# A change to a kernel

A Trainium2 kernel in raw Bass. Each change is traced through the code before it is run; then its result is given, and at the end why.

## The inputs

From the reference program:

~~~python
D_MODEL = 1024
BATCH = 1
SEQ = 1024
DEPTH = 2
CHUNK = 64
N_A = DEPTH // 2
N_B = DEPTH - N_A
HEAD_DIM = 64
H_A = D_MODEL // HEAD_DIM
D_ATT = H_A * HEAD_DIM
Q_BLOCK = 128
H_B = D_MODEL // HEAD_DIM
KV_B = 4
GROUP_B = H_B // KV_B
WINDOW = 128
N_WIN_CHUNKS = WINDOW // CHUNK
D_FF = 2816
CONV_W = 3
EPS = 1e-6
NEG = -1e30
kernel_name = "yoco_fox_swa_sink_convffn_adaln"
_drawn_inputs = setup_inputs
def setup_inputs(seed: int = 0) -> dict:
    key = jax.random.key(seed)
    ks = jax.random.split(key, 24)
    D = D_MODEL
    nrm = jax.random.normal
    f32 = jnp.float32
    return {
        "x": nrm(ks[0], (BATCH, SEQ, D), f32),
        "c": nrm(ks[1], (BATCH, D), f32),
        "ada_w": nrm(ks[2], (DEPTH, D, 6 * D), f32) * (0.5 * D ** -0.5),
        "ada_b": nrm(ks[3], (DEPTH, 6 * D), f32) * 0.02,
        "norm1_g": 1.0 + 0.02 * nrm(ks[4], (DEPTH, D), f32),
        "norm2_g": 1.0 + 0.02 * nrm(ks[5], (DEPTH, D), f32),
        "a_w_in": nrm(ks[6], (N_A, D, 3 * D_ATT + H_A), f32) * D ** -0.5,
        "a_b_f": 2.0 + 0.5 * nrm(ks[7], (N_A, H_A), f32),
        "a_w_o": nrm(ks[8], (N_A, D_ATT, D), f32) * D_ATT ** -0.5,
        "kv_ada_w": nrm(ks[9], (D, 2 * D), f32) * (0.5 * D ** -0.5),
        "kv_ada_b": nrm(ks[10], (2 * D,), f32) * 0.02,
        "kv_norm_g": 1.0 + 0.02 * nrm(ks[11], (D,), f32),
        "kv_w": nrm(ks[12], (D, 2 * KV_B * HEAD_DIM), f32) * D ** -0.5,
        "b_w_q": nrm(ks[13], (N_B, D, H_B * HEAD_DIM), f32) * D ** -0.5,
        "b_sinks": nrm(ks[14], (N_B, H_B), f32),
        "b_w_o": nrm(ks[15], (N_B, H_B * HEAD_DIM, D), f32) * (H_B * HEAD_DIM) ** -0.5,
        "ffn_w_up": nrm(ks[16], (DEPTH, D, 2 * D_FF), f32) * D ** -0.5,
        "ffn_conv_w": nrm(ks[17], (DEPTH, CONV_W, 2 * D_FF), f32) * CONV_W ** -0.5,
        "ffn_conv_b": nrm(ks[18], (DEPTH, 2 * D_FF), f32) * 0.02,
        "ffn_w_down": nrm(ks[19], (DEPTH, D_FF, D), f32) * D_FF ** -0.5,
        "final_g": 1.0 + 0.02 * nrm(ks[20], (D,), f32),
    }
def setup_inputs(seed=0):
    import zlib
    import numpy as np
    out = dict(_drawn_inputs(seed))
    spreads = {}
    factors = {'norm1_g': 8.0,
     'norm2_g': 6.618,
     'kv_ada_b': 8.0,
     'kv_norm_g': 8.0,
     'b_sinks': 4.38,
     'ffn_conv_b': 7.198,
     'final_g': 2.937}
    for name, (base, spread) in spreads.items():
        noise = np.random.default_rng([zlib.crc32(name.encode()), seed]).standard_normal(out[name].shape)
        drawn = base * np.exp(spread * noise) if base else spread * noise
        out[name] = __import__('jax').numpy.asarray(drawn.astype(out[name].dtype))
    for name, factor in factors.items():
        out[name] = (out[name] * factor).astype(out[name].dtype)
    return out
~~~

## The kernel

This version passes the check below. Parts that the changes do not touch are left out, as marked.

~~~python
from contextlib import ExitStack
import numpy as np
import concourse.bass as bass
from concourse import mybir
F32 = mybir.dt.float32
F32R = mybir.dt.float32r
ALU = mybir.AluOpType
ACT = mybir.ActivationFunctionType
P = 128
D = 1024
S = 1024
HALF = 512
KT = D // P
HD = 64
NH = D // HD
# ... lines 16 to 19 left out
NG = 4
# ... lines 21 to 32 left out
SPL = 3
# ... lines 34 to 36 left out
G_N1, G_N2, G_KV, G_FIN = 0, 16, 32, 40
TASKS = [(0, kb) for kb in range(4)] + [(1, kb) for kb in range(8)]
NT = len(TASKS)
LAG = 3
# ... lines 41 to 56 stand in the diff
PAIRS_BEHIND = [6, 7]
OUT_BEHIND = [6]
HEADS_SPLITS = {22: 0, 24: 1, 26: 2, 28: 3, 30: 4, 32: 5, 42: 6}
LOAD_6 = 34
X_EARLY = {28: 0, 30: 1}
ADA_EARLY = 27
CB_EARLY = 34
ROWS_EARLY = (38, 40, 43, 45)
OUT_A_BESIDE = {25: (0,), 28: (1,), 31: (2,), 34: (3,), 37: (4,), 40: (5,), 44: (6,)}
PAIRS = FT
NORMAL = 2
PRODUCTS = [("A11", "B11", 3), ("A12", "B21", 0), ("S1", "T1", 1), ("S2", "T2", 3), ("S4", "B22", 1),
            ("A22", "T4", 2), ("S3", "T3", 3)]
T_AT = {"T1": 0, "T3": 1, "T2": 2, "T4": 3}
BLOCKS = 4 * NORMAL + 9 * (PAIRS - NORMAL) + 4
# ... lines 72 to 106 left out
def maxima_at(counts, at):
    a = sum(counts[:at])
    return range(a, a + counts[at])
def task_span(t):
    c, kb = TASKS[t]
    lo = max(kb * P, c * HALF)
    return lo, (c + 1) * HALF - lo
def qk_part(n):
    return (n % 2, n // 2) if n < 4 else (n % 4 // 2, n % 2)
def qk_pos(n):
# ... lines 117 to 134 stand in the diff
            stair, alibi, out_t):
    ctx = ExitStack()
    with ctx:
        base = (nc.sbuf_base + 63) // 64 * 64
        K_ = 1024
        def at(name, shape, dt, kb):
            return nc.alloc_sbuf_tensor_at(name, shape, dt, offset=base + int(kb * K_))
        def sem(name):
            return ctx.enter_context(nc.semaphore(name))
        H = at("H", [P, KT, 2, S], F32R, 0)
# ... lines 145 to 149 left out
        w_spl = at("w_spl", [P, SPL, 2, 1024], F32R, 104)
# ... lines 151 to 154 left out
        V = at("V", [P, KT, 2, 6, HD], F32R, 160)
# ... lines 156 to 234 left out
        def bank(i, lo=0, hi=HALF):
            return BK[i // 4][:, i % 4, lo:hi]
        def pair(i):
# ... lines 238 to 245 left out
        w_ready = sem("w_ready")
        w_used = sem("w_used")
# ... lines 248 to 278 left out
        qk_ps = sem("qk_ps")
        qk_hi = sem("qk_hi")
        qk_lo = sem("qk_lo")
        v_ps = sem("v_ps")
        v_hi = sem("v_hi")
        v_lo = sem("v_lo")
        m_ps = sem("m_ps")
        s_read = sem("s_read")
# ... lines 287 to 293 left out
        pv_ps = sem("pv_ps")
# ... lines 295 to 385 left out
        def _(sp):
            def load(pos, u, free):
                if free is not None:
                    sp.wait_ge(w_ready, free)
                sp.dma_start(w_raw[:, u % RAW, :], w_stream[pos]).then_inc(raw_in[u % RAW], 16)
# ... lines 391 to 396 left out
            for kt in range(KT):
                sp.dma_start(ada_raw0[:, kt], ada_t.rearrange("b p k -> p b k")[:, kt:kt + 9:8]).then_inc(ada0_in[kt], 16)
                if kt == 4:
                    load(2, 2, 1)
            def store_x(h):
                for j in range(4):
                    sp.wait_ge(dn_ev, 80 + 8 * h + 2 * j + 2)
                    sp.dma_start(dX.rearrange("k p s -> p k s")[:, 2 * j:2 * j + 2, half_of(h)],
                                 X[:, 2 * j:2 * j + 2, half_of(h)]).then_inc(x_out[h], 16)
            for pos in range(3, W_TILES):
                if pos in (W_KV + 2, W_KV + 3):
                    store_x(pos - W_KV - 2)
                if pos == W_KV + 3:
                    sp.dma_start(bias_s[:], alibi).then_inc(bias_in, 16)
                if pos == W_OUT_A + 4:
                    for pr in range(KT - 2):
                        if pr == 0:
                            sp.wait_ge(qk_ps, 8 * NG)
                        for e in range(2):
                            sp.wait_ge(o_out[e], 16 * (pr + 1))
                        sp.dma_start(Hf[:, pr, 1], dO[pr]).then_inc(o_in[pr], 16)
                layer = sum(pos - RAW >= w0 for w0 in W_FFN) - 1
                if layer >= 0 and pos - RAW < W_FFN[layer] + 3 * FT:
                    sp.wait_ge(b_ready, BLOCKS * layer + last_block_of(pos - RAW - W_FFN[layer]) + 1)
# ... lines 421 to 423 left out
            for h in range(2):
                for kt in range(KT):
                    sp.wait_ge(y_done, 8 * h + kt + 1)
                    sp.dma_start(out_t[kt, :, half_of(h)], Y[:, kt, half_of(h)]).then_inc(y_out, 16)
            sp.wait_ge(y_out, 16 * 16)
        @block.gpsimd
        def _(pool):
            def split(pos, u, raw_value, free):
                pool.wait_ge(raw_in[u % RAW], raw_value)
                if free is not None:
                    pool.wait_ge(w_used, free)
# ... lines 435 to 446 left out
                last.then_inc(w_ready, 1)
            def split_vg(pos):
# ... lines 449 to 454 left out
                last.then_inc(w_ready, 1)
# ... lines 456 to 459 left out
            pool.wait_ge(v_ps, 8)
            split(3, 3, 16 * 2, 1)
            split(4, 4, 16 * 3, 2)
            pool.wait_ge(w_ready, 5)
# ... lines 464 to 471 left out
            pool.memset(V[:, :, :, 1, :].bitcast(F32), 1.0).then_inc(rows_set, 1)
            pool.wait_ge(rows_set, 5)
            pool.memset(V[:, :, :, 4, :].bitcast(F32), 0.0).then_inc(rows_set, 1)
# ... lines 475 to 483 left out
            def ffn(layer):
# ... lines 485 to 497 left out
                for p in range(NORMAL):
                    halves = [(0, 0), (1, 0), (0, 1), (1, 1)] if p == 0 else [(0, 0), (0, 1), (1, 0), (1, 1)]
                    for i, (gv, half) in enumerate(halves):
                        b, t = 4 * p + i, 2 * p + gv
                        raw(t)
                        if b < 6:
                            pool.wait_ge(w_used, tile_order(w0) - SPL + b // 2 + 1)
# ... lines 505 to 543 left out
            def add_squares(n, m, h):
                pool.wait_ge(sq_done, SQ_0[n] + 8 * h + m + 1)
                first = ss[:, half_of(h)]
                if m == 1:
                    first = sq_at(n, 0, h)
# ... lines 549 to 570 left out
        def _(pe):
            def product(dst, stat, mov, ks=range(KT), release=0):
                for k in ks:
                    for a, b in ((0, 0), (0, 1), (1, 0)):
                        last = pe.matmul(dst, stat(k, a), mov(k, b), start=(k == 0 and a + b == 0),
                                         stop=(k == KT - 1 and a == 1))
                        if release:
                            last.then_inc(w_used, release)
                            release = 0
                return last
            def h_cols(lo, n):
                return lambda k, part: H[:, k, part, lo:lo + n]
            def w_tile(u):
                return lambda k, part: w_spl[:, u % SPL, part, k * P:k * P + P]
# ... lines 585 to 604 left out
            pe.wait_ge(w_ready, 2)
            pe.wait_ge(vg_in, 1)
            for k in range(KT):
                pe.wait_ge(h_lo, k + 1)
                for tt in range(8):
                    for a, b in ((0, 0), (0, 1), (1, 0)):
                        last = pe.matmul(bank(tt, 0, 272), H[:, k, a, tt * P:tt * P + P], wvg[:, k, b, :],
                                         start=(k == 0 and a + b == 0), stop=(k == KT - 1 and a == 1))
                        if k + tt + a + b == 0:
                            last.then_inc(w_used, 2)
                    if k == KT - 1:
                        last.then_inc(v_ps, 1)
# ... lines 617 to 624 stand in the diff
                        pe.wait_ge(v_lo, n + 1)
                    pe.wait_ge(w_ready, pos + 1)
                last = product(bank(4 + n if n < 4 else 6 + n % 2), w_tile(pos), h_cols(hh * HALF, HALF), [k],
                               release=release)
                if k == KT - 1:
                    last.then_inc(qk_ps, 1)
# ... lines 631 to 633 left out
            pe.wait_ge(v_lo, 8)
# ... lines 635 to 641 left out
            pe.wait_ge(z_v, 6)
            for i in range(8):
                last = pe.transpose(bank(i // 4, i % 4 * P, i % 4 * P + P)[0:16], negFT[:, i, :], id_f[:])
# ... lines 645 to 667 stand in the diff
                    pe.wait_ge(qk_lo, 4 + c // 2)
                if h and c in (0, 8):
                    pe.wait_ge(qk_lo, 8 if h == 1 else 2 * (4 * (h // 2) + (2 if c == 0 else 3)) + e + 1)
                if c == 0:
                    if h:
                        pe.wait_ge(m_rows, h)
                    else:
                        pe.wait_ge(z_v, 7)
                elif c == 1:
                    if h:
                        pe.wait_ge(s_read, NM * h)
                else:
                    pe.wait_ge(s_read, NM * h + c - 1)
                i, half = MAXIMA[c]
                k0 = half * HALF
                n = min(HALF, (i + 1) * P - k0)
                diagonal = half == i // 4
                last = pe.matmul(bank(c % 2, 0, n), QS[pp][:, e, i * P:i * P + P], KS[pp][:, e, k0:k0 + n],
                                 start=True, stop=True)
                if diagonal:
                    last = pe.matmul(bank(c % 2, n - P, n), id_r[:], mask_r[:], start=False, stop=True,
                                     skip_group_check=True)
                last.then_inc(m_ps, 1)
            def turn_max(h):
                pe.wait_ge(nm_done, 3 * h + 3)
                pe.transpose(bank(0, 0, P)[0:16], nmx[h % 2][:], id_f[:]).then_inc(mt_ps, 1)
            def score(g, T):
                h, t = 4 * g + T // NT, T % NT
                pp, e, n_task = h // 2 % 2, h % 2, 4 * NT * g + T
                c, kb = TASKS[t]
# ... lines 698 to 701 left out
                    pe.wait_ge(rows_set, 6)
                if n_task >= 2:
                    pe.wait_ge(p_exp, n_task - 1)
# ... lines 705 to 712 stand in the diff
                diagonal = kb >= 4 * c
                last = pe.matmul(bank(b, 0, n), KL[pp][:, e, kb * P:kb * P + P], QM[pp][:, e, lo:lo + n],
                                 start=False, stop=True)
# ... lines 716 to 719 left out
            def value(g, T):
                h, t = 4 * g + T // NT, T % NT
                hl, n_task = T // NT, 4 * NT * g + T
                c, kb = TASKS[t]
# ... lines 724 to 731 stand in the diff
                e = hl % 2
                high = V[:, kb, hl // 2, e:e + 2, :].rearrange("p a b -> p (a b)")
                low = V[:, kb, hl // 2, 3 + e:5 + e, :].rearrange("p a b -> p (a b)")
                slot = n_task % NP
                pe.matmul(dst, high, PH[slot][:, 0:n], start=(kb == 0), stop=False, skip_group_check=True)
                pe.matmul(dst, low, PH[slot][:, 0:n], start=False, stop=False, skip_group_check=True)
                pe.matmul(dst, high, PL[slot][:, 0:n], start=False, stop=(kb >= 4 * c),
                          skip_group_check=True).then_inc(pv_ps, 1)
            def out_step(layer, m, k, release=0):
                for hh in range(2):
                    last = product(bank(4 + 2 * ((m + 1) % 2) + hh), w_tile([W_OUT_A, W_OUT_B][layer] + m),
# ... lines 743 to 745 left out
            def out_first(layer, ks):
                for k in ks:
                    if k == 0:
                        pe.wait_ge(w_ready, tile_order([W_OUT_A, W_OUT_B][layer]) + 1)
                        if layer:
                            pe.wait_ge(qB_lo, 16)
                        else:
                            pe.wait_ge(qk_lo, 64)
                    pe.wait_ge(o_lo, 8 * layer + k + 1)
                    out_step(layer, 0, k, int(k == 0) * layer)
            for c in range(NM):
                maximum(0, c)
                if c < 4:
                    qk_step(3, 2 * c, int(c == 0))
                    qk_step(3, 2 * c + 1)
                else:
                    for i in (2 * c - 8, 2 * c - 7):
# ... lines 763 to 788 stand in the diff
                value(NG - 1, T)
            def out_tile(layer, m):
                pe.wait_ge(w_ready, tile_order([W_OUT_A, W_OUT_B][layer] + m) + 1)
# ... lines 792 to 795 left out
            def out_last(layer):
                for h in range(2):
                    for m in (LAST, LAST + 1):
                        if h == 0:
                            pe.wait_ge(w_ready, tile_order([W_OUT_A, W_OUT_B][layer] + m) + 1)
                            pe.wait_ge(wo_ev, 10 * layer + m - 1)
                        for k in range(KT):
                            last = product(bank(4 + 2 * ((m + 1) % 2) + h), w_tile([W_OUT_A, W_OUT_B][layer] + m),
# ... lines 804 to 808 left out
            def out_two(layer, ks):
                out_first(layer, ks)
                pe.wait_ge(w_ready, tile_order([W_OUT_A, W_OUT_B][layer] + 1) + 1)
                if layer:
                    pe.wait_ge(o_addB, 64)
                else:
                    pe.wait_ge(p_exp, NT * NH)
# ... lines 816 to 819 left out
            def ffn(layer):
# ... lines 821 to 834 left out
                def first_pair():
                    for h in range(2):
                        for k in range(KT):
# ... lines 838 to 840 left out
                            for gv in range(2):
                                for x, y in ((0, 0), (0, 1), (1, 0)):
# ... lines 843 to 846 left out
                                    if h + k + gv + x + y == 0:
                                        last.then_inc(w_used, 1)
# ... lines 849 to 942 left out
            pe.wait_ge(w_ready, tile_order(W_KV) + 1)
            for h in range(2):
                for kv, k in [(0, 0), (0, 1), (1, 0), (1, 1)] + [(i % 2, i // 2) for i in range(4, 2 * KT)]:
                    if kv == 0:
                        pe.wait_ge(h_lo, H_0[2] + 8 * h + k + 1)
                    if h + k == 0 and kv:
                        pe.wait_ge(w_ready, tile_order(W_KV + 1) + 1)
# ... lines 950 to 1041 left out
        def _(act):
# ... lines 1043 to 1047 left out
            def vg_high(pos):
                act.wait_ge(raw_in[pos], 16)
                nc.scalar.activation(wvg[:, 4 * pos:4 * pos + 4, 0, 0:256], w_raw[:, pos, :].rearrange("p (k n) -> p k n", n=256),
                                     ACT.Copy).then_inc(w_hi, 1)
# ... lines 1052 to 1074 left out
            def first_root():
                logs()
                act.wait_ge(sum_ps, 8)
                nc.scalar.activation(rstd[:], pair(0), ACT.Ln, bias=eps_s[:], scale=1.0 / D).then_inc(rt_done, 1)
# ... lines 1079 to 1086 left out
            def modulate(hn, used=None):
                sh = MODS[hn][2]
                for k in range(KT):
# ... lines 1090 to 1099 left out
                    nc.scalar.activation(H[:, k, 0], src, ACT.Identity, scale=a, bias=b).then_inc(h_hi, 1)
                    if hn == 0 and k == 5:
                        act.wait_ge(raw_in[0], 32)
                        nc.scalar.activation(w_spl[:, 2, 0], w_raw[:, 0], ACT.Copy).then_inc(w_hi, 1)
# ... lines 1104 to 1151 left out
            nc.scalar.activation(wvg[:, :, 0, 256:272], wf_raw[:], ACT.Copy).then_inc(const_r, 1)
            modulate(0)
            def load_negf(h):
                act.dma_start(negF[:, h % 2, :], dF[h:h + 1, :].partition_broadcast(P)[:, 0, :]
                              ).then_inc(nf_in[h % 2], 16)
# ... lines 1157 to 1163 left out
            def qk_high(n, e):
                pp, (is_k, hh) = n // 4 % 2, qk_part(n)
                act.wait_ge(qk_ps, n + 1)
                rows = bank(4 + n if n < 4 else 6 + n % 2)[64 * e:64 * e + 64]
                cols = slice(hh * HALF, hh * HALF + HALF)
                if is_k:
                    nc.scalar.activation(KS[pp][64:128, e, cols], rows, ACT.Copy)
                    nc.scalar.activation(KS[pp][0:64, e, cols], rows, ACT.Copy).then_inc(qk_hi, 1)
# ... lines 1172 to 1183 stand in the diff
                c, kb = TASKS[T % NT]
                n = task_span(T % NT)[1]
                act.wait_ge(s_ps, n_task + 1)
                if n_task >= NP:
                    act.wait_ge(pv_ps, n_task - NP + 1)
                nc.scalar.activation(PF[n_task % NP][:, 0:n], bank(4 + n_task % 2, 0, n), ACT.Exp,
                                     bias=negFT[:, kb, h:h + 1]).then_inc(p_exp, 1)
            def high_task(g, T):
                n_task = 4 * NT * g + T
                n = task_span(T % NT)[1]
                act.wait_ge(p_exp, n_task + 1)
                nc.scalar.activation(PH[n_task % NP][:, 0:n], PF[n_task % NP][:, 0:n], ACT.Copy).then_inc(p_hi, 1)
            def log_sums(chunk):
                h, c = chunk // 2, chunk % 2
                act.wait_ge(pv_ps, NT * h + 4 + 8 * c)
                if chunk >= 2:
                    act.wait_ge(o_add, chunk - 1)
                e = h % 2
                nc.scalar.activation(rec[64 * c:64 * c + 64, :], bank(2 + chunk % 2)[64 - 64 * e:128 - 64 * e],
                                     ACT.Ln).then_inc(o_ln, 1)
            def inverse_sums(chunk):
                c = chunk % 2
                act.wait_ge(o_ln, chunk + 1)
                nc.scalar.activation(rec[64 * c:64 * c + 64, :], rec[64 * c:64 * c + 64, :], ACT.Exp,
                                     scale=-1.0).then_inc(o_rec, 1)
            def send_head(h):
                act.wait_ge(o_add, 2 * (h + 1))
# ... lines 1211 to 1217 stand in the diff
                    if step == LAG + 2:
                        inverse_sums(chunk)
                    if step == LAG + 5 and chunk % 2 and chunk < 2 * 14:
                        send_head(chunk // 2)
            def load_x(j):
                act.dma_start(X[:, 2 * j:2 * j + 2], x_t.rearrange("k p s -> p k s")[
# ... lines 1224 to 1237 stand in the diff
            act.wait_ge(z_v, 7)
            act.dma_start(dF, nF16[:]).then_inc(f_out, 16)
            act.wait_ge(f_out, 16)
            load_negf(0)
            load_negf(1)
            for n in (2, 3, 4, 5):
# ... lines 1244 to 1257 stand in the diff
                    high_task(g, T)
                    for n in qk_done(g, T):
# ... lines 1260 to 1272 stand in the diff
                        if T == ADA_EARLY:
                            load_ada(0)
                        if T in X_EARLY:
# ... lines 1276 to 1280 left out
                        if T == CB_EARLY:
                            act.wait_ge(s_read, NM * (NH - 1))
                            act.dma_start(cbO[:], dC[0:1, :].partition_broadcast(P)[:, 0, :]).then_inc(cbo_in, 16)
            act.wait_ge(o_add, 31)
            nc.scalar.activation(H[:, 7, 0, 0:HALF], O_st[:, 0:HALF], ACT.Copy)
            log_sums(31)
            inverse_sums(31)
            act.wait_ge(o_add, 32)
            nc.scalar.activation(H[:, 7, 0, HALF:S], O_st[:, HALF:S], ACT.Copy).then_inc(o_hi, 1)
            act.wait_ge(pv_ps, NT * NH)
# ... lines 1291 to 1298 left out
            def ffn(layer):
                n0, d0 = BLOCKS * layer, 96 * layer
                def t_high(kk, which):
                    act.wait_ge(tt_f, 12 * layer + 3 * kk + (1 if which == 0 else 3))
                    nc.scalar.activation(TB[:, kk, 0, 2 * which:2 * which + 2, :], (T13, T24)[which][:],
                                         ACT.Copy).then_inc(tt_hi, 1)
                def block_high(p, i):
# ... lines 1306 to 1321 left out
                    nc.scalar.activation(block_at(layer, b, 0), src, ACT.Copy).then_inc(b_hi, 1)
# ... lines 1323 to 1327 left out
                def u_copy_of(p, i, dst, b, sums):
# ... lines 1329 to 1331 left out
                    nc.scalar.activation(dst[:], bank(b), ACT.Copy).then_inc(u_copy, 1)
# ... lines 1333 to 1343 left out
                def high(it, s):
# ... lines 1345 to 1349 left out
                    nc.scalar.activation(hid_at(it, s, 0), cV[:, s].rearrange("p (a b) -> p a b", a=2),
                                         ACT.Copy).then_inc(hid_hi, 1)
                def load_ada(p, i):
                    done, n, half, _ = ada_steps(p)
# ... lines 1354 to 1497 left out
            def pair_high(k):
                act.wait_ge(o_in[k], 16 * (2 if k < KT - 1 else 1))
                nc.scalar.activation(H[:, k, 0], Hf[:, k, 1], ACT.Copy).then_inc(o_hi, 1)
            for u in range(35):
                if 2 <= u <= 33:
# ... lines 1503 to 1506 left out
                    nc.scalar.activation(PTB[v % 2][:, 0], bank(2 + v % 2), ACT.Copy).then_inc(ptB_hi, 1)
                if u >= 7 and u % 4 == 3:
                    send_pair(u // 4 - 1)
                if u >= 3:
                    v = u - 3
                    act.wait_ge(pvB_ps, v + 1)
                    for e in range(2):
# ... lines 1514 to 1516 left out
                        nc.scalar.activation(O_tmpB[64 * e:64 * e + 64], src[:, :, e, :], ACT.Copy).then_inc(o_tmpB, 1)
# ... lines 1518 to 1553 left out
        def _(dve):
            V_ = nc.vector
            def add_squares(n, m, h=None):
                half = slice(0, S) if h is None else half_of(h)
                if h is None:
                    first, src = sq[:, 0], sq[:, m % 2]
# ... lines 1560 to 1565 left out
                if m > 1:
                    dve.wait_ge(ss_done, added)
                    first = ss[:, half]
                V_.tensor_tensor(ss[:, half], first, src, ALU.add).then_inc(ss_done, 1)
# ... lines 1570 to 1577 left out
            def low(hn, k):
                dve.wait_ge(h_hi, H_0[hn] + k + 1)
                V_.tensor_tensor(H[:, k, 1], hf[:, k % 2], H[:, k, 0].bitcast(F32), ALU.subtract).then_inc(h_lo, 1)
# ... lines 1581 to 1590 left out
            def half_low(hn, k, h):
                dve.wait_ge(h_hi, H_0[hn] + 8 * h + k + 1)
                V_.tensor_tensor(H[:, k, 1, half_of(h)], hf_at(hn, k, h), H[:, k, 0, half_of(h)].bitcast(F32),
                                 ALU.subtract).then_inc(h_lo, 1)
# ... lines 1595 to 1626 left out
            V_.tensor_tensor(wvg[:, :, 1, 256:272], wf_raw[:], wvg[:, :, 0, 256:272].bitcast(F32),
                             ALU.subtract).then_inc(vg_in, 1)
# ... lines 1629 to 1634 left out
                    first_mods(k + AHEAD)
                if k:
                    low(0, k)
            dve.wait_ge(const_in, 16 * 3)
# ... lines 1639 to 1664 stand in the diff
                rows = bank(4 + n if n < 4 else 6 + n % 2)[64 * e:64 * e + 64]
                cols = slice(hh * HALF, hh * HALF + HALF)
                if is_k:
                    V_.tensor_tensor(KL[pp][0:64, e, cols], rows, KS[pp][0:64, e, cols].bitcast(F32),
                                     ALU.subtract).then_inc(qk_lo, 1)
                else:
                    V_.scalar_tensor_tensor(QS[pp][64:128, e, cols], rows, QSCALE, QS[pp][0:64, e, cols].bitcast(F32),
                                            ALU.mult, ALU.subtract).then_inc(qk_lo, 1)
            def row_max(h, c):
                i, half = MAXIMA[c]
                k0 = half * HALF
                n = min(HALF, (i + 1) * P - k0)
                dve.wait_ge(m_ps, NM * h + c + 1)
                if c == 0:
                    dve.wait_ge(nf_in[h % 2], 16 * (h // 2 + 1))
                V_.tensor_tensor_reduce(bank(c % 2, 0, n), bank(c % 2, 0, n), negF[:, h % 2, k0:k0 + n], 1.0, NEG,
                                        ALU.add, ALU.max, mx[h % 2][:, i + 4 * half:i + 4 * half + 1]
                                        ).then_inc(s_read, 1)
            def negate_max(h):
                m, nm = mx[h % 2], nmx[h % 2]
                dve.wait_ge(s_read, NM * h + NM)
                V_.tensor_tensor(m[:, 4:8], m[:, 4:8], m[:, 8:12], ALU.max).then_inc(nm_done, 1)
                dve.wait_ge(nm_done, 3 * h + 1)
                V_.tensor_scalar(nm[:, 0:8].bitcast(F32R), m[:, 0:8], -1.0, None, ALU.mult).then_inc(nm_done, 1)
                dve.wait_ge(nm_done, 3 * h + 2)
                V_.scalar_tensor_tensor(nm[:, 8:16], m[:, 0:8], -1.0, nm[:, 0:8], ALU.mult,
                                        ALU.subtract).then_inc(nm_done, 1)
            def max_rows(h):
                dve.wait_ge(mt_ps, h + 1)
                V_.tensor_tensor(QM[h // 2 % 2][64:80, h % 2, :].rearrange("p (i q) -> p i q", i=8),
                                 bank(0, 0, P)[0:16][:, None, :].to_broadcast([16, 8, P]),
                                 sel[0:16, :, None].to_broadcast([16, 8, P]), ALU.mult).then_inc(m_rows, 1)
            def low_task(g, T):
                n_task = 4 * NT * g + T
                n = task_span(T % NT)[1]
                dve.wait_ge(p_hi, n_task + 1)
                V_.tensor_tensor(PL[n_task % NP][:, 0:n], PF[n_task % NP][:, 0:n], PH[n_task % NP][:, 0:n].bitcast(F32),
                                 ALU.subtract).then_inc(p_lo, 1)
            def normalize(chunk):
                h, c = chunk // 2, chunk % 2
                e = h % 2
                dve.wait_ge(o_rec, chunk + 1)
                if c == 0 and h >= 2:
                    dve.wait_ge(o_out[e], 16 * (h // 2))
# ... lines 1709 to 1715 stand in the diff
                dve.wait_ge(adao_in[m % 2], 16 * (m // 2 + 1))
                if m == 0:
                    dve.wait_ge(cbo_in, 16)
                for i in rows or range(3 + (m < G2_EARLY)):
                    mod_row(ada_raw_o[m % 2][:, i], cbO[:], M_G1 + KT * i + m)
            def o_low(k):
                dve.wait_ge(o_hi, k + 1)
                V_.tensor_tensor(H[:, k, 1], Hf[:, k, 1], H[:, k, 0].bitcast(F32), ALU.subtract).then_inc(o_lo, 1)
# ... lines 1724 to 1734 left out
            for c in range(NM):
                row_max(0, c)
                if c == 5:
                    qk_low(3, 0)
                    qk_low(3, 1)
            negate_max(0)
            max_rows(0)
            for n in (4, 5):
# ... lines 1743 to 1766 stand in the diff
                            negate_max(4 * g + hl + 1)
                        if t == 10:
                            max_rows(4 * g + hl + 1)
                    behind(g, T)
                    for n in qk_done(g, T - 1) if T else []:
# ... lines 1772 to 1779 stand in the diff
                        mods_of_tile(0, [ROWS_EARLY.index(T)])
            low_task(NG - 1, 4 * NT - 1)
            normalize(31)
            dve.wait_ge(o_hi, 8)
            V_.tensor_tensor(H[:, 7, 1], O_st[:], H[:, 7, 0].bitcast(F32), ALU.subtract).then_inc(o_lo, 1)
            def out_proj(layer):
                n, hn = 1 + 2 * layer, [1, 4][layer]
                gc = M_G1 + M_L1 * layer
                def residual(m, h=None):
# ... lines 1789 to 1791 left out
                    V_.scalar_tensor_tensor(X[:, m, half], pair(b) if h is None else bank(b + h), mods[:, gc + m:gc + m + 1],
# ... lines 1793 to 1829 left out
            def ffn(layer):
                d0, gc = 96 * layer, M_G2 + M_L1 * layer
                def t_sums(kk):
# ... lines 1833 to 1835 left out
                    V_.tensor_tensor(T13[:], TBf[:, kk, 0, 1:4:2, :], TBf[:, kk, 0, 0:2, :], ALU.subtract).then_inc(tt_f, 1)
                    dve.wait_ge(tt_f, f + 1)
                    V_.tensor_tensor(T24[:, 0], TBf[:, kk, 0, 3, :], T13[:, 0], ALU.subtract).then_inc(tt_f, 1)
                    dve.wait_ge(tt_f, f + 2)
                    V_.tensor_tensor(T24[:, 1], T24[:, 0], TBf[:, kk, 0, 2, :], ALU.subtract).then_inc(tt_f, 1)
                    for i, t in enumerate((T13, T24)):
                        dve.wait_ge(tt_hi, 8 * layer + 2 * kk + i + 1)
                        V_.tensor_tensor(TB[:, kk, 1, 2 * i:2 * i + 2, :], t[:], TB[:, kk, 0, 2 * i:2 * i + 2, :].bitcast(F32),
                                         ALU.subtract).then_inc(tt_lo, 1)
# ... lines 1845 to 1857 left out
                def low_part(it, s):
                    dve.wait_ge(hid_hi, FT * layer + 2 * it + s + 1)
                    V_.tensor_tensor(hid_at(it, s, 1), cV[:, s].rearrange("p (a b) -> p a b", a=2),
                                     hid_at(it, s, 0).bitcast(F32), ALU.subtract).then_inc(hid_lo, 1)
# ... lines 1862 to 1884 left out
                def mod_half(p, i):
                    done, n, half, first = ada_steps(p)
# ... lines 1887 to 1980 left out
            for b in range(4):
                dve.wait_ge(kb_hi, 4 + b + 1)
                V_.tensor_tensor(VB[:, 2 * b:2 * b + 2, :, 1, :],
                                 bank(4 + b).rearrange("p (t h d) -> p t h d", t=2, h=4),
                                 VB[:, 2 * b:2 * b + 2, :, 0, :].bitcast(F32), ALU.subtract).then_inc(kb_lo, 1)
# ... lines 1986 to 1998 left out
            def pair_low(k):
                dve.wait_ge(o_hi, 8 + k + 1)
                V_.tensor_tensor(H[:, k, 1], Hf[:, k, 1], H[:, k, 0].bitcast(F32), ALU.subtract).then_inc(o_lo, 1)
            for u in range(35):
# ... lines 2003 to 2020 left out
                if 2 <= u <= 33:
                    v = u - 2
                    dve.wait_ge(ptB_hi, v + 1)
                    V_.tensor_tensor(PTB[v % 2][:, 1], bank(2 + v % 2), PTB[v % 2][:, 0].bitcast(F32),
                                     ALU.subtract).then_inc(ptB_lo, 1)
# ... lines 2026 to 2059 left out
def layout(i):
    f = np.float32
    a = {k: np.asarray(v) for k, v in i.items()}
    def stationary(w, m):
        return w[:, m * P:m * P + P].reshape(KT, P, P).transpose(1, 0, 2).reshape(P, 1024)
    def moving(w, n0):
        t = w[:, n0:n0 + 256].reshape(2, 4, P, 256).transpose(0, 2, 1, 3).reshape(2, P, 1024)
        return [t[0], t[1]]
# ... lines 2068 to 2077 stand in the diff
        ups = lambda j: [stationary(up, j), stationary(up, FT + j)]
        half = lambda it, h: np.concatenate([dn[(2 * it + s) * P:(2 * it + s + 1) * P, HALF * h:HALF * h + HALF]
                                             for s in range(2)], axis=1)
        out = []
        for p in range(PAIRS):
            out += ups(p)
            if p >= NORMAL:
                out.append(half((p - NORMAL) // 2, p % 2))
        return out + [half(FT // 2 - 1, 0), half(FT // 2 - 1, 1)]
    tiles += ffn(0)
    tiles += [stationary(a["kv_w"], m) for m in range(2)] + moving(a["kv_w"], KV * HD)
    tiles += [stationary(a["b_w_q"][0], m) for m in range(8)]
    tiles += [stationary(a["b_w_o"][0], m) for m in range(8)]
    tiles += ffn(1)
# ... lines 2092 to 2111 left out
def kernel(**inputs):
# ... lines 2113 to 2117 left out
    for name in INPUTS:
        v = np.ascontiguousarray(laid[name])
        arrays[f"in_{name}"] = v
        args.append(nc.dram_tensor(f"in_{name}", v.shape, mybir.dt.from_np(v.dtype), kind="ExternalInput").ap())
    args.append(nc.dram_tensor("out_0", (KT, P, S), F32, kind="ExternalOutput").ap())
# ... lines 2123 to 2125 left out
~~~

## The check

Each version is built for the chip and then run in the instruction-level simulator with its race detector on. The run must end, and the outputs must be finite and agree with the reference within bounds. A version can fail by a data race, a semaphore race, a deadlock, NaN or inf, wrong values, a read of memory that it has not written, or a refusal by the build. The simulator fills memory that was never written with NaN and refuses most reads of bytes that still belong to an earlier tile.

## Change 1, to the kernel above

~~~diff
--- before.py
+++ after.py
@@ -41,16 +41,12 @@
 NP = 4
 MAXIMA = [(i, 0) for i in range(8)] + [(i, 1) for i in range(4, 8)]
 NM = len(MAXIMA)
-MAX_V = [0, 0, 0, 3, 3, 3, 3, 0]
-MAX_K = (1, 4, 7)
 MAX_T = [[2, 1, 1, 1, 1, 1, 1, 2, 2, 0, 0, 0], [0, 0, 2, 1, 2, 1, 2, 1, 2, 1, 0, 0]]
-MAX_T.append(MAX_T[0])
-V_EARLY = 3
-V_TASK = 4 * NT - V_EARLY
+MAX_T += MAX_T
 PREFACE = 16
-FILL_1 = [2] * 16
-FILL_1_FIRST = [2] * 8
-FILL_2 = [0] * (2 * NT) + [1, 1, 1, 1, 1, 2] * 2 + [3, 2, 2, 2] * 2
+FILL = [2] * 8 + [3, 2, 3, 2, 3, 3]
+FILL_FIRST = [2] * 8
+V_TASK = 2 * NT - KT
 PAIR_LOADS = {27: (0, 1, 2), 28: (3, 4), 30: (5,), 33: (6,)}
 PAIR_SPLITS = {28: (0,), 29: (1,), 30: (2,), 31: (3,), 32: (4,), 33: (5,)}
 OUT_BESIDE = {30: (0,), 31: (1,), 32: (2,), 33: (3,), 34: (4, 5)}
@@ -117,18 +113,17 @@
     pair = n // 4
     if pair == 0:
         return 2 + n % 2
-    return 6 * (pair // 2) + 4 * (pair % 2) + n % 4 // 2
+    return 3 * pair + (pair == 1) + n % 4 // 2
 def qk_steps(g, T):
-    if T < 2 * NT:
-        fill, done, first = (FILL_1, 0, 8 * g + 4) if g else (FILL_1_FIRST, PREFACE, 4)
-    elif g < NG - 1:
-        fill, done, first = FILL_2, 0, 8 * g + 8
-    else:
+    r, t = 2 * g + T // (2 * NT) + 1, T % (2 * NT)
+    fill, done = (FILL, 0) if r > 1 else (FILL_FIRST, PREFACE)
+    if 2 * r >= NH or t >= len(fill):
         return []
-    if T >= len(fill):
-        return []
-    a = done + sum(fill[:T])
-    return [(first + i // KT, i % KT) for i in range(a, a + fill[T])]
+    a = done + sum(fill[:t])
+    return [(4 * r + i // KT, i % KT) for i in range(a, a + fill[t])]
+def v_beside(g, T):
+    q, t = divmod(4 * NT * g + T, 2 * NT)
+    return [(q + 1, t - V_TASK)] if t >= V_TASK and 1 <= q < NH // 2 - 1 else []
 def qk_done(g, T):
     return [n for n, k in (qk_steps(g, T - 1) if T else []) if k == KT - 1]
 def program(nc, x_t, c_row, ada_t, mod_b, gains, w_stream, w_f, b_f, sinks, conv, ident, mask,
@@ -617,8 +612,8 @@
             def qk_step(n, k, release=0):
                 pos, hh = qk_pos(n), qk_part(n)[1]
                 if k == 0:
-                    if n >= 8 and n % 8 in (4, 5):
-                        pe.wait_ge(v_lo, 8 * (n // 8) + 7 + n % 2)
+                    if n >= 12 and n % 4 < 2:
+                        pe.wait_ge(v_lo, 8 * (n // 4 - 2) + 7 + n % 2)
                     if n >= 4:
                         pe.wait_ge(qk_lo, 2 * (n - 1))
                     else:
@@ -645,23 +640,15 @@
             last.then_inc(f_ps, 1)
             for k in range(KT):
                 qk_step(2, k)
-            def v_step(g, tt, between=True):
+            def v_step(r, tt):
                 if tt == 0:
-                    pe.wait_ge(w_ready, 6 * g + 4)
+                    pe.wait_ge(w_ready, 3 * r + 3)
                 if tt < 2:
-                    pe.wait_ge(qk_lo, 2 * (8 * g + 3 + tt))
+                    pe.wait_ge(qk_lo, 2 * (4 * r + 3 + tt))
                 else:
-                    pe.wait_ge(v_lo, 8 * g + tt - 1)
-                maxima = list(maxima_at(MAX_V, tt)) if between else []
-                for k in range(KT):
-                    last = product(bank(6 + tt % 2, 0, 256), lambda k, a: H[:, k, a, tt * P:tt * P + P],
-                                   lambda k, b: w_spl[:, 2 - k // 4 * 2, b, (k % 4) * 256:(k % 4) * 256 + 256], [k])
-                    if k == KT - 1:
-                        last.then_inc(v_ps, 1)
-                    if maxima and k in MAX_K:
-                        maximum(4 * g, maxima.pop(0))
-                    if between and tt == 7 and k == 2:
-                        turn_max(4 * g)
+                    pe.wait_ge(v_lo, 8 * (r - 1) + tt - 1)
+                product(bank(6 + tt % 2, 0, P), lambda k, a: H[:, k, a, tt * P:tt * P + P], w_tile(3 * r + 2)
+                        ).then_inc(v_ps, 1)
             def maximum(h, c):
                 pp, e = h // 2 % 2, h % 2
                 if h == 0 and c % 4 == 0:
@@ -705,8 +692,8 @@
                 b = 4 + n_task % 2
                 first = pe.matmul(bank(b, 0, n), KS[pp][:, e, kb * P:kb * P + P], QS[pp][:, e, lo:lo + n],
                                   start=True, stop=False)
-                if T == 0:
-                    first.then_inc(w_used, 2 if g else 1)
+                if T % (2 * NT) == 0 and g + T != 2 * NT:
+                    first.then_inc(w_used, 1)
                 for p in qk_done(g, T):
                     if p % 2:
                         first.then_inc(w_used, 1)
@@ -724,8 +711,8 @@
                 lo, n = task_span(t)
                 chunk = 2 * h + c
                 pe.wait_ge(p_lo, n_task + 1)
-                if T < NT:
-                    pe.wait_ge(v_lo, 8 * g + kb + 1 if g else 8)
+                if hl % 2 == 0:
+                    pe.wait_ge(v_lo, 8 * (h // 2 - 1) + kb + 1 if h >= 4 else 8)
                 if kb == 0 and chunk >= 2:
                     pe.wait_ge(o_add, chunk - 1)
                 dst = bank(2 + chunk % 2, lo - c * HALF, HALF)
@@ -763,26 +750,24 @@
                         qk_step(4 + i // KT, i % KT, int(i == 0))
             turn_max(0)
             for g in range(NG):
-                for tt in range(V_EARLY, 8) if g else ():
-                    v_step(g, tt)
-                    if tt < V_EARLY + LAG:
-                        value(g - 1, 4 * NT - LAG + tt - V_EARLY)
                 for T in range(4 * NT):
                     hl, t = T // NT, T % NT
                     score(g, T)
                     if T >= LAG:
                         value(g, T - LAG)
-                    maxima = list(maxima_at(MAX_T[hl], t)) if hl < 3 else []
+                    elif g:
+                        value(g - 1, 4 * NT - LAG + T)
+                    maxima = list(maxima_at(MAX_T[hl], t)) if 4 * g + hl + 1 < NH else []
                     steps = qk_steps(g, T)
                     while maxima or steps:
                         if maxima:
                             maximum(4 * g + hl + 1, maxima.pop(0))
                         if steps:
                             qk_step(*steps.pop(0))
-                    if hl < 3 and t == 10:
+                    for r, tt in v_beside(g, T):
+                        v_step(r, tt)
+                    if 4 * g + hl + 1 < NH and t == 10:
                         turn_max(4 * g + hl + 1)
-                    if g < NG - 1 and T >= V_TASK:
-                        v_step(g + 1, T - V_TASK, False)
                     if g == NG - 1:
                         out_first(0, OUT_A_BESIDE.get(T, ()))
             for T in range(4 * NT - LAG, 4 * NT):
@@ -1172,12 +1157,15 @@
                 else:
                     nc.scalar.activation(QM[pp][0:64, e, cols], rows, ACT.Copy, scale=QSCALE)
                     nc.scalar.activation(QS[pp][0:64, e, cols], rows, ACT.Copy, scale=QSCALE).then_inc(qk_hi, 1)
-            def v_high(g, j):
-                b, tt = (6 + j % 2, j) if g else ((4 + j) % 8, (4 + j) % 8)
-                act.wait_ge(v_ps, 8 * g + (j if g else tt) + 1)
-                if g:
-                    act.wait_ge(pv_ps, 4 * NT * g - 7 + j)
-                nc.scalar.activation(V[:, tt, :, 0:3:2, :], bank(b, 0, 256).rearrange("p (a e d) -> p a e d", a=2, e=2),
+            def first_v_high(j):
+                tt = (4 + j) % 8
+                act.wait_ge(v_ps, tt + 1)
+                nc.scalar.activation(V[:, tt, :, 0:3:2, :], bank(tt, 0, 256).rearrange("p (a e d) -> p a e d", a=2, e=2),
+                                     ACT.Copy).then_inc(v_hi, 1)
+            def v_high(r, tt):
+                act.wait_ge(v_ps, 8 * (r - 1) + tt + 1)
+                act.wait_ge(pv_ps, 2 * NT * (r - 1))
+                nc.scalar.activation(V[:, tt, r % 2, 0:3:2, :], bank(6 + tt % 2, 0, P).rearrange("p (e d) -> p e d", e=2),
                                      ACT.Copy).then_inc(v_hi, 1)
             def exp_task(g, T):
                 h, n_task = 4 * g + T // NT, 4 * NT * g + T
@@ -1211,7 +1199,7 @@
                 e = h % 2
                 act.dma_start(dO[h // 2, 64 * e:64 * e + 64, :], O_st[64 * e:64 * e + 64, :]).then_inc(o_out[e], 16)
             def behind(g, T):
-                for chunk in range(8 * g, 8 * g + 7):
+                for chunk in range(8 * g - (g > 0), 8 * g + 7):
                     step = T - NT * (chunk // 2 - 4 * g) - 3 - 8 * (chunk % 2)
                     if step == LAG + 1:
                         log_sums(chunk)
@@ -1224,14 +1212,14 @@
                     :, 2 * j:2 * j + 2]).then_inc(x_in[j], 16)
             act.wait_ge(c_out, 16)
             act.wait_ge(z_v, 2)
-            v_high(0, 0)
-            v_high(0, 1)
+            first_v_high(0)
+            first_v_high(1)
             act.wait_ge(z_v, 3)
             nc.scalar.activation(ze[:], za[:], ACT.Exp, scale=-1.0).then_inc(z_a, 1)
             act.wait_ge(z_a, 1)
             nc.scalar.activation(zl[:], ze[:], ACT.Ln, bias=one_s[:]).then_inc(z_a, 1)
             for j in range(2, 8):
-                v_high(0, j)
+                first_v_high(j)
             for n in range(2):
                 qk_high(n, 0)
                 qk_high(n, 1)
@@ -1244,14 +1232,6 @@
                 qk_high(n, 0)
                 qk_high(n, 1)
             for g in range(NG):
-                for tt in range(V_EARLY, 8) if g else ():
-                    if tt == V_EARLY:
-                        v_high(g, tt - 1)
-                    v_high(g, tt)
-                    if tt in (5, 6):
-                        (log_sums, inverse_sums)[tt - 5](8 * g - 1)
-                    if tt == 7:
-                        send_head(4 * g - 1)
                 for T in range(4 * NT):
                     hl, t = T // NT, T % NT
                     exp_task(g, T)
@@ -1260,13 +1240,13 @@
                         qk_high(n, 0)
                     for n in qk_done(g, T - 1) if T else []:
                         qk_high(n, 1)
-                    if g < NG - 1 and T > V_TASK:
-                        v_high(g + 1, T - V_TASK - 1)
+                    for r, tt in v_beside(g, T - 1):
+                        v_high(r, tt)
                     behind(g, T)
-                    if T == 1 and 4 * g + 2 < NH:
-                        act.wait_ge(s_read, NM * (4 * g + 1))
-                        load_negf(4 * g + 2)
-                    if t == 10 and hl < 3 and 4 * g + hl + 3 < NH:
+                    if T == 1 and g == 0:
+                        act.wait_ge(s_read, NM)
+                        load_negf(2)
+                    if t == 10 and 4 * g + hl + 3 < NH:
                         act.wait_ge(s_read, NM * (4 * g + hl + 2))
                         load_negf(4 * g + hl + 3)
                     if g == NG - 1:
@@ -1639,26 +1619,30 @@
             V_.tensor_tensor(sel[0:16, :], id_f[0:16, 0:8], id_f[0:16, 8:16], ALU.add)
             for b in range(2):
                 V_.memset(QM[b][64:128].bitcast(F32), 0.0)
-            def v_low(g, j):
-                b, tt = (6 + j % 2, j) if g else ((4 + j) % 8, (4 + j) % 8)
-                dve.wait_ge(v_hi, 8 * g + j + 1)
-                V_.tensor_tensor(V[:, tt, :, 3:6:2, :], bank(b, 0, 256).rearrange("p (a e d) -> p a e d", a=2, e=2),
+            def first_v_low(j):
+                tt = (4 + j) % 8
+                dve.wait_ge(v_hi, j + 1)
+                V_.tensor_tensor(V[:, tt, :, 3:6:2, :], bank(tt, 0, 256).rearrange("p (a e d) -> p a e d", a=2, e=2),
                                  V[:, tt, :, 0:3:2, :].bitcast(F32), ALU.subtract).then_inc(v_lo, 1)
+            def v_low(r, tt):
+                dve.wait_ge(v_hi, 8 * (r - 1) + tt + 1)
+                V_.tensor_tensor(V[:, tt, r % 2, 3:6:2, :], bank(6 + tt % 2, 0, P).rearrange("p (e d) -> p e d", e=2),
+                                 V[:, tt, r % 2, 0:3:2, :].bitcast(F32), ALU.subtract).then_inc(v_lo, 1)
             dve.wait_ge(v_ps, 8)
             for b in range(2):
                 V_.tensor_tensor(zb[:, 4 * b:4 * b + 4, :], BK[b][:, :, 256:272],
                                  bf_s[:, None, :].to_broadcast([P, 4, 16]), ALU.add).then_inc(z_v, 1)
             dve.wait_ge(z_v, 2)
             V_.scalar_tensor_tensor(za[:], zb[:], -1.0, zb[:], ALU.mult, ALU.max).then_inc(z_v, 1)
-            v_low(0, 0)
-            v_low(0, 1)
+            first_v_low(0)
+            first_v_low(1)
             dve.wait_ge(z_v, 3)
             V_.tensor_scalar(zb[:], zb[:], 0.0, None, ALU.min).then_inc(z_v, 1)
             dve.wait_ge(z_v, 4)
             dve.wait_ge(z_a, 2)
             V_.tensor_tensor(lf[:], zb[:], zl[:], ALU.subtract).then_inc(z_v, 1)
             for j in range(2, 8):
-                v_low(0, j)
+                first_v_low(j)
             def qk_low(n, e):
                 pp, (is_k, hh) = n // 4 % 2, qk_part(n)
                 dve.wait_ge(qk_hi, 2 * n + e + 1)
@@ -1709,7 +1693,7 @@
                 V_.tensor_tensor(O_st[64 * e:64 * e + 64, c * HALF:c * HALF + HALF], bank(2 + chunk % 2)[64 * e:64 * e + 64],
                                  rec[64 * c:64 * c + 64, :], ALU.mult).then_inc(o_add, 1)
             def behind(g, T):
-                for chunk in range(8 * g, 8 * g + 7):
+                for chunk in range(8 * g - (g > 0), 8 * g + 7):
                     if T - NT * (chunk // 2 - 4 * g) - 3 - 8 * (chunk % 2) == LAG + 3:
                         normalize(chunk)
             def mods_of_tile(m, rows=None):
@@ -1743,24 +1727,13 @@
                 qk_low(n, 0)
                 qk_low(n, 1)
             for g in range(NG):
-                for tt in range(V_EARLY, 8) if g else ():
-                    if tt == V_EARLY:
-                        low_task(g - 1, 4 * NT - 1)
-                        v_low(g, tt - 1)
-                    for c in maxima_at(MAX_V, tt):
-                        row_max(4 * g, c)
-                    if tt == 6:
-                        negate_max(4 * g)
-                    if tt == 7:
-                        max_rows(4 * g)
-                    v_low(g, tt)
-                    if tt == 6:
-                        normalize(8 * g - 1)
                 for T in range(4 * NT):
                     hl, t = T // NT, T % NT
                     if T:
                         low_task(g, T - 1)
-                    if hl < 3:
+                    elif g:
+                        low_task(g - 1, 4 * NT - 1)
+                    if 4 * g + hl + 1 < NH:
                         for c in maxima_at(MAX_T[hl], t):
                             row_max(4 * g + hl + 1, c)
                         if t == 8 + hl % 2:
@@ -1772,8 +1745,8 @@
                         qk_low(n, 0)
                     for n in qk_done(g, T - 2) if T > 1 else []:
                         qk_low(n, 1)
-                    if g < NG - 1 and T > V_TASK:
-                        v_low(g + 1, T - V_TASK - 1)
+                    for r, tt in v_beside(g, T - 1):
+                        v_low(r, tt)
                     if g == NG - 1 and T in HEADS_SPLITS:
                         o_low(HEADS_SPLITS[T])
                     if g == NG - 1 and T in ROWS_EARLY:
@@ -2068,10 +2041,9 @@
     w_in = a["a_w_in"][0]
     wq, wk, wv = w_in[:, 0:D], w_in[:, D:2 * D], w_in[:, 2 * D:3 * D]
     tiles = []
-    for g in range(NG):
-        pair = [stationary(wq, 2 * g), stationary(wk, 2 * g)]
-        tiles += pair + moving(wv, 256 * g) if g else moving(wv, 0) + pair
-        tiles += [stationary(wq, 2 * g + 1), stationary(wk, 2 * g + 1)]
+    tiles += moving(wv, 0)
+    for r in range(NH // 2):
+        tiles += [stationary(w, r) for w in ((wq, wk, wv) if r > 1 else (wq, wk))]
     tiles += [stationary(a["a_w_o"][0], m) for m in range(8)]
     def ffn(l):
         up, dn = a["ffn_w_up"][l], a["ffn_w_down"][l]
~~~

### Trace

1. Hunks in order.
- Constants: `MAX_V`, `MAX_K`, `V_EARLY` go; `MAX_T` becomes four rows; `FILL`, `FILL_FIRST` and `V_TASK = 2*NT - KT = 16` arrive.
- Helpers: `qk_pos`, `qk_steps`, new `v_beside`.
- PE: `qk_step` wait on `v_lo`; `v_step(r, tt)` on banks 6/7, 128 columns, one tile; `w_used` increments in `score`; `value` wait; main loop without a preface between groups.
- ACT: `first_v_high`/`v_high` into `V[:, tt, r % 2]`; `behind` range; `load_negf` schedule.
- DVE: `first_v_low`/`v_low`; `behind`; main loop.
- `layout`: tile order becomes wv(0..255), then q,k for pairs 0 and 1, then q,k,v for pairs 2 to 7.
- Unchanged: the SP queue, the pool queue and `HEADS_SPLITS`.

2. Tile positions. 0,1 are v; 2,3 pair 0; 4,5 pair 1; pair r>1 gives 3r, 3r+1, 3r+2, ending at 23, so 24 tiles as before. `qk_pos`: pair 1 gives 3+1=4 and 5; pair 2 gives 6,7; pair 7 gives 21,22. `w_tile(3*r + 2)` is slot 2 and `stationary(wv, r)` is laid out [p, k*128+n], which is what the moving operand reads. These match.

3. qk schedule. q=0 (g=0, T<24): `FILL_FIRST` gives steps 16..31, n=6,7. q=1: r=2, `FILL` sums to 16+16=32, n=8..11, ending at t=13. q=6 (g=3, T<24): r=7, n=28..31, ending at T=13. q=7: 2r=16, empty. `v_beside` gives r=2 at q=1 through r=7 at q=6, t=16..23. So the last v products are at g=3, T=16..23.

4. Does `w_used` stay one per tile? 2 at the first v matmul, 3 at n=3, 4 at n=4, 5 at score(0,0), 6 after n=7 (T=8). g=0, T=24 is skipped by `g + T != 2 * NT`, rightly, since no v tile was used in q=0. Then 7 after n=9, 8 after n=11, 9 at score(1,0). The last period: tile 21 gives 22, tile 22 gives 23 at score(3,14), tile 23 gives 24 at score(3,24). The count balances at 24.

5. Banks 6/7. `v_step(2,0)` waits `qk_lo` 22, which is n=10 read by DVE; tt=1 waits 24. tt=2 waits `v_lo` 9, tt=7 waits 14. n=12 waits 8*1+7=15, n=13 waits 16. Each lies one bank user back. The low of tt=0 is issued at t=17 on DVE and PE waits at t=18; no cycle appears. For tt=7, `v_beside(g,-1)` is divmod(48g-1, 24)=(2g-1, 23), so it is picked up at T=0; at g=0, q=-1 gives nothing.

6. V contents. Is pair slot r%2 still read when overwritten? `act.wait_ge(pv_ps, 2 * NT * (r - 1))`: r=2 waits 24, all of pair 0; r=7 waits 144, all of pair 5. The low part follows through `v_hi`. Reader: h=4, kb=0 waits `v_lo` 9; h=14, kb=7 waits 8*6+8=56, the total. Closed.

7. Maxima across the group edge. h=4 is taken at g=0, hl=3 with `MAX_T[3]`: c=0 at t=2 waits `qk_lo` 2*(8+2)+1=21, n=10, finished on PE at period t=10. `load_negf(4g+6)` at hl=3, t=10 waits `s_read` 12*(4g+5), reached by t=9. Initial loads 0,1, then 2 at T=1, then 3 onward, each once.

8. Chunk 8g-1: step = T+12-11 = T+1, so log at T=3, inverse at T=4, normalize at T=5, send at T=7. The value of chunk 8g+1 is issued at T=7 and waits `o_add` 8g, reached at T=5. PE at T=0..2 issues `value(g-1, 45+T)`, so `pv_ps` is complete by T=2. This holds.

9. Who else touches H, which the moved v products read? The SP queue at `pos == W_OUT_A + 4` (28) does `sp.wait_ge(qk_ps, 8 * NG)` and then `sp.dma_start(Hf[:, pr, 1], dO[pr])` for pr 0..5. `o_low` reads `Hf[:, k, 1]` and `H[:, k, 0]` and writes `H[:, k, 1]`, and `pair_high` copies `Hf[:, k, 1]` to `H[:, k, 0]`, so Hf is the fp32 view of H; its allocation line is left out. Formerly the last v products (g=3 preface) came before n=28..31 on PE, so `qk_ps` 32 covered every reader of H. Now `qk_ps` reaches 32 at T=13, while `v_step(7, 0..7)` reads `H[:, k, a, tt*P:...]` for all k and both a at T=16..23.

10. Could another wait hold SP back? The `o_out[e]` wait for pr=0 is 16; for pr=5 it is 96, head 11, sent at g=3, T=7 by step 8. None covers T=16..23. Reaching pos 28 takes load(27). RAW is 2: ACT reads tile 2 in `w_raw[:, 0]` at `raw_in[0]` 32, and split(4) waits for 48. By `load(2, 2, 1)` the free value is pos-1, so load(27) waits `w_ready` 26, tile 25 split; by `split(3,..,1)` and `split(4,..,2)` that needs `w_used` 23, given at score(3,14). The general calls are left out, but the pattern agrees with the ffn form. The tile 23 release (24 at T=24) gates load(28), which stands after the DMAs in the loop body. Nothing on this path waits for the `v_ps` counts of pair 7.

11. So from about T=14 the DMA into `H[:, 0, 1]` may run beside the reads at T=16..23. The Trainium skill (the DMA bandwidth and descriptors page) says DMA engines do not wait on semaphores: any wait is made by the issuing sequencer before dispatch. No edge runs from the v matmuls to this DMA.

12. A second write to check: `HEADS_SPLITS` has 22: 0, the split of pair 0 at g=3, T=22 (DVE does `o_low(0)` at T=22 after `o_hi`). The `o_in` wait leads back to SP and so does not by itself order this write after the v products.

13. Ranking. Counts, banks and V slots hold, and no deadlock or illegal operand was found: the 128-column moving operand and the 2 KiB banks are in range. The unordered overwrite of H under the last v products is present on every schedule as a missing edge. If it landed early it would also give wrong values in heads 14 and 15, but the race detector should meet the conflicting access first. Forecast: a data race on H between SP's load of `dO` and the PE's v products of pair 7.

Verdict before the run: it fails with a data race (chance of passing: 4 in 100).

### Result

The version failed with a data race.

~~~text
RaceCondition: Single-core race (core 0)
WRITE(Hf_50) without proper synchronization with prior op READ(H_49) which is PE instruction #3162, but this WRITE is only synchronized with PE instructions through #3134. The current op is SDMA packets on HWDGE queue of SP (qSPDynamicHW) engines 0,1,2,3,4,5,6,7,8,9,10,11,12,13,14,15 (#40 on engine 0).
Prior Instruction I-7038 :  PE Matmult out=[dt.float32@bank1_set+1024:[[2048, 128], [1, 128]]] in=[dt.float32r@w_spl_55_set+4096:[[6144, 128], [1, 128]], dt.float32r@H_49_set+1024:[[16384, 128], [1, 128]]] start_tensor_calc=False stop_tensor_calc=False tile_size=(128, 128) tile_position=(0, 0) 
Current Instruction I-229 :  SP DMACopy wait:S[o_out1]>=16 out=[dt.float32@Hf_50_set+1024:[[16384, 128], [1, 1024]]] in=[dt.float32@scratch_o_set:[[1024, 128], [1, 1024]]] queue=qSPDynamicHW mode=Copy oob_is_err=True cce_op=AluOpType.bypass single_packet=False ant_dge_precooked=True  update:S[o_in0]+=16
~~~

## Trying a fix

Steps 9 and 10: PE #3162, `v_step` reading `H[:, k, a, ...]`, follows `qk_ps` 32; SP's I-229 writes Hf unordered. SP must wait for `v_ps` 56. Likewise `out_first` at T=25 writes bank 7 while `v_low(7, 7)`, DVE T=24, may read it; PE must wait for `v_lo` 56.

~~~diff
--- before.py
+++ after.py
@@ -408,4 +408,5 @@
                         if pr == 0:
                             sp.wait_ge(qk_ps, 8 * NG)
+                            sp.wait_ge(v_ps, 8 * (NH // 2 - 1))
                         for e in range(2):
                             sp.wait_ge(o_out[e], 16 * (pr + 1))
@@ -739,4 +740,5 @@
                         else:
                             pe.wait_ge(qk_lo, 64)
+                            pe.wait_ge(v_lo, 8 * (NH // 2 - 1))
                     pe.wait_ge(o_lo, 8 * layer + k + 1)
                     out_step(layer, 0, k, int(k == 0) * layer)
~~~

Both counts end at 8 + 6 * 8 = 56. The risk is a cycle: DVE waits for `o_hi` at T=22, but `v_low(7, 5)` comes first there, and PE's T=23 needs only exp 21, `p_lo` of task 20 and `v_lo` 54. At T=25, `v_low(7, 7)` needs nothing later from PE. The `o_in` chain then also orders the splits of step 12. A hidden fault in a left-out line remains possible. Chance of passing: 87 in 100.

The patched version passed the check.

The pass confirms that SP's wait for `v_ps` 56 cures the reported race and brings no deadlock in the simulator; the patched version was not run on a chip. The `v_lo` 56 wait was never run alone, so its need rests on the code. The patch gives up the overlap of the `dO` loads with pair 7's v products. For bank 7, starting `OUT_A_BESIDE` at T=27 would also serve, through the `p_lo` wait in `value`.

## Why change 1 failed

The wait must count the last reader, or something ordered after it. In the passing kernel the last v products stood in the g=3 preface, before n=28..31 on PE, so `qk_ps` 32 covered every projection read of H. The same preface protected the banks: n=29 waited for `v_lo` 32 at T=4 of the g=3 loop, before `out_first` at T=25.

By the code, the rule is broken at bank 7 too: `o_low(0)` at T=22 precedes `v_low(7, 7)` on DVE, so `o_lo` 1 does not count that read.

A chip can be harmed, since the Trainium skill (DMA bandwidth and descriptors) states that DMA engines do not wait on semaphores: any wait is made by the issuing sequencer before dispatch, and the failing code puts none there that counts pair 7's v products.

The trace in hindsight. Steps 9 to 11 decided it and hold. The counts of 24 tiles, `v_ps` 56, `qk_ps` 32 at T=13 and `w_used` 23 at score(3,14) recount correctly. Step 10 extends the printed calls to left-out loads, and step 9 infers the Hf alias from use; the message settles the alias. Step 5 follows banks 6/7 through `v_step` and `qk_step` and does not go on to `out_first`, whose first step at T=25 writes both banks. Step 13's claim that the banks hold is therefore false for bank 7. Step 12's second write, the split at T=22, rests on a left-out body and was not run to a report. In the patched version the `o_in` wait, if it stands there, descends from `v_ps` 56.

To carry over. When a change moves the last readers of a buffer past another stage, check every queue that later overwrites the buffer, unchanged ones included: its wait must count the new last reader or something ordered after it; a count of the stage that used to come last no longer covers that reader.
